# A change to a kernel

A Trainium2 kernel in Tile. Each change is traced through the code before it is run; then its result is given, and at the end why.

## The inputs

From the reference program:

~~~python
D_MODEL = 1024
BATCH = 1
SEQ = 512
DEPTH = 2
CHUNK = 64
N_META = 16
Q_BLOCK = 128
N_A = max(1, DEPTH // 2)
N_B = DEPTH - N_A
N_HEADS = 8
A_HEAD_DIM = D_MODEL // N_HEADS
A_KV_HEADS = 2
IDX_HEADS = 8
IDX_DIM = 64
TOPK_MAX = 256
A_Q = N_HEADS * A_HEAD_DIM
A_KV = A_KV_HEADS * A_HEAD_DIM
A_IDXQ = IDX_HEADS * IDX_DIM
A_SPLITS = [A_Q, A_Q + A_KV, A_Q + 2 * A_KV, A_Q + 2 * A_KV + A_IDXQ,
            A_Q + 2 * A_KV + A_IDXQ + IDX_DIM]
A_IN = A_Q + 2 * A_KV + A_IDXQ + IDX_DIM + IDX_HEADS
B_HEAD_DIM = D_MODEL // (2 * N_HEADS)
B_V_DIM = 2 * B_HEAD_DIM
B_Q = 2 * N_HEADS * B_HEAD_DIM
B_KV = 2 * N_HEADS * B_HEAD_DIM + N_HEADS * B_V_DIM
REL_BUCKETS = 32
REL_MAX_DIST = 128
D_FF = 2816
CONV_W = 3
EPS = 1e-6
NEG_INF = -1e30
FAR_CHUNK = 1 << 30
kernel_name = "yoco_dsa_diffattn_convffn_trunk"
_drawn_inputs = setup_inputs
def setup_inputs(seed: int = 0) -> dict:
    key = jax.random.key(seed)
    ks = jax.random.split(key, 26)
    f32 = jnp.float32
    def nrm(k, shape, scale):
        return jax.random.normal(k, shape, f32) * scale
    def gain(k, shape):
        return 1.0 + 0.05 * jax.random.normal(k, shape, f32)
    return {
        "x": nrm(ks[0], (BATCH, SEQ, D_MODEL), 1.0),
        "meta_tokens": nrm(ks[1], (N_META, D_MODEL), 1.0),
        "rel_table": nrm(ks[2], (REL_BUCKETS, N_HEADS), 0.5),
        "ln_attn_g": gain(ks[3], (DEPTH, D_MODEL)),
        "ln_ffn_g": gain(ks[4], (DEPTH, D_MODEL)),
        "w_in_a": nrm(ks[5], (N_A, D_MODEL, A_IN), D_MODEL ** -0.5),
        "w_o_a": nrm(ks[6], (N_A, A_Q, D_MODEL), A_Q ** -0.5),
        "qn_a": gain(ks[7], (N_A, A_HEAD_DIM)),
        "kn_a": gain(ks[8], (N_A, A_HEAD_DIM)),
        "kv_norm_g": gain(ks[9], (D_MODEL,)),
        "w_kv_b": nrm(ks[10], (D_MODEL, B_KV), D_MODEL ** -0.5),
        "kn_b": gain(ks[11], (B_HEAD_DIM,)),
        "w_q_b": nrm(ks[12], (N_B, D_MODEL, B_Q), D_MODEL ** -0.5),
        "qn_b": gain(ks[13], (N_B, B_HEAD_DIM)),
        "lam_q1": nrm(ks[14], (N_B, B_HEAD_DIM), 0.1),
        "lam_k1": nrm(ks[15], (N_B, B_HEAD_DIM), 0.1),
        "lam_q2": nrm(ks[16], (N_B, B_HEAD_DIM), 0.1),
        "lam_k2": nrm(ks[17], (N_B, B_HEAD_DIM), 0.1),
        "subln_b": gain(ks[18], (N_B, B_V_DIM)),
        "w_o_b": nrm(ks[19], (N_B, N_HEADS * B_V_DIM, D_MODEL), (N_HEADS * B_V_DIM) ** -0.5),
        "w_up": nrm(ks[20], (DEPTH, D_MODEL, 2 * D_FF), D_MODEL ** -0.5),
        "conv_w": nrm(ks[21], (DEPTH, CONV_W, 2 * D_FF), CONV_W ** -0.5),
        "conv_b": nrm(ks[22], (DEPTH, 2 * D_FF), 0.01),
        "w_down": nrm(ks[23], (DEPTH, D_FF, D_MODEL), D_FF ** -0.5),
    }
def setup_inputs(seed=0):
    import zlib
    import numpy as np
    out = dict(_drawn_inputs(seed))
    spreads = {}
    factors = {'qn_a': 4.619,
     'kn_a': 4.793,
     'lam_q1': 200.0,
     'conv_b': 4.514,
     'kn_b': 3.111,
     'qn_b': 3.179,
     'subln_b': 2.944}
    for name, (base, spread) in spreads.items():
        noise = np.random.default_rng([zlib.crc32(name.encode()), seed]).standard_normal(out[name].shape)
        drawn = base * np.exp(spread * noise) if base else spread * noise
        out[name] = __import__('jax').numpy.asarray(drawn.astype(out[name].dtype))
    for name, factor in factors.items():
        out[name] = (out[name] * factor).astype(out[name].dtype)
    return out
~~~

## The kernel

This version passes the check below. Parts that the changes do not touch are left out, as marked.

~~~python
import heapq
import math
import concourse.bass as bass
import concourse.tile as tile
from concourse import mybir
from concourse._compat import with_exitstack
from concourse.masks import make_identity
F32 = mybir.dt.float32
F32R = mybir.dt.float32r
AF = mybir.ActivationFunctionType
OP = mybir.AluOpType
PSUM = bass.MemoryType.PSUM
# ... lines 13 to 15 left out
T = 528
NM = 16
NB = 4
HN = (272, 256)
# ... lines 20 to 27 left out
C_G = 0
# ... lines 29 to 45 left out
    def tile(self, shape, dt, tag, name, bufs=None):
        return self.p.tile(shape, dt, tag=tag, name=name, bufs=self.b[tag])
class Weights:
    RAW = 3
    RING = {"w": 3, "s": 2}
    def __init__(self, nc, pool, par):
        self.nc, self.pool, self.par = nc, pool, par
        self.units, self.loads, self.raw, self.out = [], [], {}, {}
        self.loaded = self.scaled = self.ready = self.taken = self.freed = 0
        self.held = {"w": 0, "s": 0}
        self.sums, self.summed = {}, 0
        self.extra = None
    def add(self, src, n=8, m=128, g=None, lo="v", fold=None):
        self.units.append(("c", (len(self.loads),), n, m, lo))
        self.loads.append((src, n, m, g, fold))
    def add_pair(self, a, b):
        r = (len(self.loads), len(self.loads) + 1)
        for kind in ("G", "S12", "S34", "A22"):
            self.units.append((kind, r, 8, 128, "p" if kind == "A22" else "v"))
        for src in (a, b):
            self.loads.append((src, 8, 128, None, None))
    def load(self):
        src, n, m, g, fold = self.loads[self.loaded]
        raw = self.pool.tile([128, 8, 128], F32, tag="raw", name="raw", bufs=self.RAW)
        dst = raw[:, :n, :m]
        self.nc.sync.dma_start(dst if fold is None else dst.rearrange("p (a k) c -> p a k c", a=fold), src)
        self.raw[self.loaded] = raw
        self.loaded += 1
    def scale(self):
        src, n, m, g, fold = self.loads[self.scaled]
        if g is not None:
# ... lines 77 to 81 left out
    def add_up(self):
        kind, rs = self.units[self.summed][:2]
        if self.ring(kind) == "s":
            g, v = (self.raw[r] for r in rs)
            t = self.extra.tile([128, 8, 128], F32, tag="S", name="S", bufs=2)
            add = self.nc.gpsimd.tensor_tensor
            if kind == "S12":
                add(t[:, 0:4], v[:, 0:4], v[:, 4:8], op=OP.add)
                add(t[:, 4:8], t[:, 0:4], g[:, 0:4], op=OP.subtract)
                self.s2 = t[:, 4:8]
            else:
                add(t[:, 0:4], g[:, 0:4], v[:, 0:4], op=OP.subtract)
                add(t[:, 4:8], g[:, 4:8], self.s2, op=OP.subtract)
            self.sums[self.summed] = t
        self.summed += 1
    def can_add_up(self):
# ... lines 98 to 100 left out
        if self.ring(kind) == "s":
            return self.extra is not None and rs[-1] < self.scaled and len(self.sums) < 2
        return True
    def split(self):
        nc = self.nc
        kind, rs, n, m, lo = self.units[self.ready]
        ring = self.ring(kind)
        pool, tag = (self.pool, "") if ring == "w" else (self.extra, "s")
        if ring == "s":
            r = self.sums.pop(self.ready)
# ... lines 111 to 115 left out
        hi = pool.tile([128, 8, 128], F32R, tag=tag + "hi", name="hi", bufs=self.RING[ring])
        lt = pool.tile([128, 8, 128], F32R, tag=tag + "lo", name="lo", bufs=self.RING[ring])
        nc.scalar.copy(hi[:, :n, :m], r)
        eng = nc.vector if lo == "v" else nc.gpsimd
        eng.tensor_tensor(lt[:, :n, :m], r, hi[:, :n, :m].bitcast(F32), op=OP.subtract)
# ... lines 121 to 123 left out
        self.out[self.ready] = (hi, lt)
        self.held[ring] += 1
        self.ready += 1
    def can_split(self):
# ... lines 128 to 131 left out
        if ring == "s" and self.extra is None:
# ... lines 133 to 160 left out
class Trunk:
# ... lines 162 to 167 left out
    def pool(self, name, bufs=1, space=None):
        kw = {} if space is None else {"space": space}
        return self.tc.tile_pool(name=name, bufs=bufs, **kw)
    def pe(self, us):
        self.clock += us
        if self.bg is not None:
# ... lines 174 to 177 left out
    def poll(self):
        while self.later and self.later[0][0] <= self.clock:
            heapq.heappop(self.later)[2]()
        while self.bg is not None and self.credit > 0:
# ... lines 182 to 190 left out
    def fill(self, us):
        end = self.clock + us
        while self.filler is not None and self.clock < end:
            try:
                if next(self.filler) is False:
# ... lines 196 to 201 left out
    def drain(self):
        while self.filler is not None:
            c = self.clock
            self.fill(1e6)
            assert self.filler is None or self.clock > c, "filler is blocked"
    def run(self, gen):
        for _ in gen:
            self.poll()
    def mm(self, out, w, x, k, s, kw=0, kx=0, m=128, start=0, first=False, last=False):
        c0 = start if s == 0 else 0
# ... lines 212 to 215 left out
        for p, (wi, xi) in enumerate(((0, 0), (0, 1), (1, 0))):
# ... lines 217 to 219 left out
    def lin(self, x, evac, n=8, m=128, start=0, halves=(0, 1), w=None, kw=0, kx=0, done=True, tag="sp"):
        if w is None:
# ... lines 222 to 230 left out
    def halves(self, name):
        return tuple(self.ps.tile([128, 512], F32, tag="one", name=name) for _ in range(2))
# ... lines 233 to 237 left out
    def setup(self):
# ... lines 239 to 255 left out
        for s in (1, 0):
            c = slice(HO[s], HO[s] + HN[s])
# ... lines 258 to 283 left out
    def plan_weights(self):
        a, add = self.a, self.wt.add
        add(a["w_in"][16][:, :, 0:72], m=72)
        for j in range(4):
            add(a["w_in"][12 + j], lo="v" if j < 2 else "p")
        for j in range(8, 12):
            add(a["w_in"][j], lo="p")
        for j in range(8):
            add(a["w_in"][j], lo="p")
        wo = a["w_o_a"].rearrange("(a m) p k c -> a p m k c", m=2)
        for g in range(2):
            for j in range(4):
                add(wo[j][:, :, 4 * g:4 * g + 4, :], lo="p" if g == 0 else "v", fold=2)
        self.plan_ffn(0)
        for p in range(4):
            for src, j, g in self.project_order(p):
                add(a[src][j], g=C_G + 8 * g)
        for m in range(KC):
            add(a["w_o_b"][m][:, 0:6, :], n=6)
        wo = a["w_o_b"].rearrange("(a m) p k c -> a p m k c", m=4)
        for j in range(2):
            add(wo[j][:, :, 6:8, :], fold=4)
        self.plan_ffn(1)
    def project_order(self, p):
        return [("w_kv", p, 2), ("w_kv", 4 + p, 2), ("w_q", p, 3), ("w_q", 4 + p, 3),
                ("w_kv", 8 + 2 * p, 2), ("w_kv", 9 + 2 * p, 2)]
    PARTS = ((0, 6), (6, 12), (12, 17), (17, 22))
    PLAIN = 2
    def plan_ffn(self, l):
        wu, wd = self.a["w_up"][l], self.a["w_down"][l]
        for f in range(NF):
            if f < self.PLAIN:
                for e in range(2):
                    self.wt.add(wu[f + NF * e])
            else:
                self.wt.add_pair(wu[f], wu[f + NF])
            for f0, f1 in self.PARTS:
                if f == (f1 if f1 < NF else NF - 1):
                    for m in range(KC):
                        self.wt.add(wd[m][:, f0:f1, :], n=f1 - f0)
    def table(self, func, after=None):
        src = self.warm[:, 0:1] if after is None else after
        self.nc.scalar.activation(self.warm[:src.shape[0], 1:2], src, func, scale=0.0)
    def lam(self, tmp):
        nc, par = self.nc, self.par
        lam = tmp.tile([128, 4], F32, name="lam")
        junk = tmp.tile([128, 64], F32, name="junk")
        for s in range(2):
            c = C_LAM + 128 * s
            nc.vector.tensor_tensor_reduce(out=junk, in0=par[:, c:c + 64], in1=par[:, c + 64:c + 128],
                                           scale=1.0, scalar=0.0, op0=OP.mult, op1=OP.add,
                                           accum_out=lam[:, s:s + 1])
        nc.scalar.activation(lam[:, 0:2], lam[:, 0:2], AF.Exp)
        nc.vector.tensor_sub(lam[:, 2:3], lam[:, 1:2], lam[:, 0:1])
        nc.vector.tensor_scalar(self.nlam, lam[:, 2:3], 1.0, -LAM_INIT, op0=OP.mult, op1=OP.add)
    HALF_REL = ((0, 512), (512, NREL))
    def bias_table(self, ps, tmp):
        nc = self.nc
        b = ps.tile([128, 1024], F32, tag="sp", name="btab")
        for (c0, c1), oh in zip(self.HALF_REL, self.oh):
            row = tmp.tile([8, T], F32, tag="q", name="brow", bufs=16)
            n = c1 - c0
            nc.tensor.matmul(b[:8, c0:c0 + n], self.tab, oh[:, :n], start=True, stop=True)
            nc.vector.tensor_scalar(row[:, :n], b[:8, c0:c0 + n], -1.0, None, op0=OP.mult)
            nc.gpsimd.dma_start(self.nbias[:, :, c0:c1], row[:, None, :n].to_broadcast([8, 128, n]))
        self.pe(2.2)
        big = tmp.tile([64, 64], F32, name="big")
        nc.gpsimd.memset(big, BIG)
        nc.gpsimd.dma_start(
            bass.AP(tensor=self.nbias.tensor, offset=self.nbias.offset + 127 + 464,
                    ap=[[NREL - 1, 64], [128 * NREL, 8], [1, 64]]), big[:, None, :].to_broadcast([64, 8, 64]))
        nc.gpsimd.dma_start(
            self.mbias, bass.AP(tensor=self.nbias.tensor, offset=self.nbias.offset + 127 + 400,
                                ap=[[NREL - 1, 16], [128 * NREL, 8], [1, 16]]))
    def bias(self, pool, i, h, bufs):
        if i < 0:
            return self.mbias[:, h, :]
        k = n_keys(i)
        t = pool.tile([128, T], F32, tag="nb", name="nb", bufs=bufs)
        self.nc.sync.dma_start(
            t[:, :k], bass.AP(tensor=self.nbias.tensor,
                              offset=self.nbias.offset + h * 128 * NREL + 127 + 528 - k,
                              ap=[[NREL - 1, 128], [1, k]]))
        return t[:, :k]
    def xtile(self, s):
        n = HN[s] + 8 * s
        full = tuple(self.X.tile([128, 8, n], F32R, tag=f"x{w}{s}", name=f"x{w}{s}") for w in "hl")
        return tuple(t[:, :, 8 * s:] for t in full) + full
    def add_h(self, m, ps, s, start=0, whole=False):
        c0 = start if s == 0 else HO[1]
        c1 = T if s == 1 or whole else HN[0]
        self.nc.vector.tensor_tensor(self.h[m][:, c0:c1], ps[:, 240 + c0:240 + c1], self.h[m][:, c0:c1], op=OP.add)
    def norm_sum(self, tmp, s, m, start=0):
        nc = self.nc
        c0, n = (start, HN[s] - start) if s == 0 else (HO[s], HN[s])
        acc = self.acc[s][:, :n]
        if m == 0:
            nc.scalar.activation(acc, self.h[m][:, c0:c0 + n], AF.Square)
        else:
# ... lines 383 to 389 stand in the diff
        w = n // nt
        def stats():
            st = ps.tile([128, 512], F32, tag="one", name="st")
            for c in range(nt):
                nc.tensor.matmul(st[:w, 2 * c:2 * c + 2], self.acc[s][:, c * w:(c + 1) * w], self.ones,
                                 start=True, stop=True)
            r = tmp.tile([128, 16], F32, tag="nr", name="nr", bufs=2)
            nc.scalar.activation(r[:w, 0:2 * nt], st[:w, 0:2 * nt], AF.Sqrt, bias=self.eps[:w], scale=1.0 / D)
            nc.vector.reciprocal(r[:w, 8:8 + 2 * nt], r[:w, 0:2 * nt])
            self.pe(0.214 * nt)
            self.defer(0.5 * gap, lambda: apply(r))
        def apply(r):
            R = ps.tile([128, 512], F32, tag="one", name="R")
            for c in range(nt):
                nc.tensor.transpose(R[:, c * w:(c + 1) * w], r[:w, 8 + 2 * c:9 + 2 * c].to_broadcast([w, 128]),
                                    self.ident[:w, :w])
            self.pe(0.107 * nt)
            dst[s] = self.xtile(s)
            xh, xl = dst[s][:2]
            o = c0 - HO[s]
            for m in range(KC):
                xf = tmp.tile([128, T], F32, tag=self.xx[0], name="nxf", bufs=self.xx[1])
                hm = self.h[m][:, c0:c0 + n]
                if g is None:
                    nc.vector.tensor_tensor(xf[:, :n], hm, R[:, :n], op=OP.mult)
# ... lines 415 to 422 stand in the diff
        st = self.ps.tile([128, 512], F32, tag="one", name="stk")
        rhs = self.ones if groups == 1 else self.ind
        for c in range(6):
            self.nc.tensor.matmul(st[:88, 2 * c:2 * c + 2], sq[:, 88 * c:88 * (c + 1)], rhs, start=True, stop=True)
        self.pe(6 * 0.214)
        return st
    def query_stats(self, sq, rhs, blocks=range(-1, NB)):
        st = self.ps.tile([128, 512], F32, tag="one", name="stq")
        for b in blocks:
            c0, n = q_cols(b)
            c = 2 * b if b >= 0 else 8
            self.nc.tensor.matmul(st[:n, c:c + 2], sq[:, c0:c0 + n], rhs, start=True, stop=True)
        self.pe(len(blocks) * 0.214)
        return st
    def replicate(self, tmp, r, groups):
        nc = self.nc
        R = self.ps.tile([128, 1024], F32, tag="sp", name="Rk")
        if groups > 1:
            w = 128 // groups
            ex = tmp.tile([128, 6, 128], F32, tag="ex", name="ex")
            nc.gpsimd.tensor_scalar(ex[:88].rearrange("p c (g w) -> p c g w", g=groups),
                                    r[:88, :, :, None].to_broadcast([88, 6, groups, w]), 1.0, 1.0,
                                    op0=OP.mult, op1=OP.mult)
        for c in range(6):
            src = r[:88, c, 0:1].to_broadcast([88, 128]) if groups == 1 else ex[:88, c, :]
            nc.tensor.transpose(R[:, 248 + 88 * c:336 + 88 * c], src, self.ident[:88, :88])
        self.pe(6 * 0.107)
        return R[:, 248:776]
    def values(self, vp, vf, tag, dst, bufs=1):
        nc = self.nc
        vt = self.ps.tile([128, 1024], F32, tag="sp", name="vt")
        for c in range(5):
            k0, n = key_chunk(c)
            nc.tensor.transpose(vt[:n, c * 128:(c + 1) * 128], vf[:, k0:k0 + n], self.ident)
        self.pe(5 * 0.107)
        vh = vp.tile([128, 5, 128], F32R, tag=tag + "h", name="vh", bufs=bufs)
        vl = vp.tile([128, 5, 128], F32R, tag=tag + "l", name="vl", bufs=bufs)
        for n, c0, c1 in ((128, 0, 4), (16, 4, 5)):
            v = vt[:n, 128 * c0:128 * c1].rearrange("p (c d) -> p c d", d=128)
            nc.scalar.copy(vh[:n, c0:c1], v)
            nc.vector.tensor_tensor(vl[:n, c0:c1], v, vh[:n, c0:c1].bitcast(F32), op=OP.subtract)
        dst.append((vh, vl))
    def mixer_a(self):
        nc, par = self.nc, self.par
        self.xx, self.tm = ("xx", 8), ("tm", 3)
        with self.pool("ap") as ap:
            A = {"ap": ap, "ps": self.ps, "x": [None, None]}
            self.start_a(A)
            self.index_a(A)
            self.attend_a(A)
    def start_a(self, A):
        nc, ap, ps, x = self.nc, A["ap"], A["ps"], A["x"]
        wt = self.wt
        self.tab = ap.tile([32, 8], F32, name="tab")
        nc.scalar.dma_start(self.tab, self.a["table"])
        self.oh = []
        for c0, c1 in self.HALF_REL:
            self.oh.append(ap.tile([32, T], F32, tag="q", name="oh", bufs=16))
            nc.scalar.dma_start(self.oh[-1][:, :c1 - c0], self.a["onehot"][:, c0:c1])
        for s in (1, 0):
            c0, n = HO[s], HN[s]
            sq = []
            for j in range(4):
                t = ap.tile([128, 2, 272], F32, tag="q", name="nsq", bufs=16)
                nc.scalar.activation(t[:, :, :n], self.hall[:, 2 * j:2 * j + 2, c0:c0 + n], AF.Square)
                sq.append(t)
            for a, b in ((0, 1), (2, 3), (0, 2)):
                nc.vector.tensor_tensor(sq[a][:, :, :n], sq[a][:, :, :n], sq[b][:, :, :n], op=OP.add)
            nc.vector.tensor_tensor(self.acc[s], sq[0][:, 0, :n], sq[0][:, 1, :n], op=OP.add)
            self.norm(ap, s, x, C_G)
            if s == 1:
                self.flush()
                wt.pump()
        jobs = [(ps.tile([128, 1024], F32, tag="sp", name="lin"), wt.take(), m, c)
                for m, c in ((72, 0), (128, NM))]
        jobs.append((self.halves("linh"), wt.take(), 128, NM))
        self.run(self.lin_many(x, jobs, 1))
        self.flush()
        self.run(self.lin_many(x, jobs, 0))
        kp, qp, qp1 = (j[0] for j in jobs)
# ... lines 503 to 508 left out
        for b in (0, 64):
            nc.vector.tensor_tensor(klst[b:b + 64], kp[0:64, 240:768], kst[0:64].bitcast(F32), op=OP.subtract)
# ... lines 511 to 519 left out
        def evac(p):
            for e in range(2):
# ... lines 522 to 527 left out
                for u, o, n, c in parts:
                    src = u[a:a + 64, o:o + n]
                    nc.scalar.copy(t[a:a + 64, c:c + n], src)
                    nc.vector.tensor_tensor(t[b:b + 64, c:c + n], src, t[a:a + 64, c:c + n].bitcast(F32),
                                            op=OP.subtract)
                qi.append(t)
# ... lines 534 to 540 left out
    def index_a(self, A):
# ... lines 542 to 545 left out
        def kv():
            for j in range(2):
# ... lines 548 to 560 left out
                def apply(kg, r):
# ... lines 562 to 566 left out
                    nc.gpsimd.tensor_tensor(kl, kg, kh.bitcast(F32), op=OP.subtract)
                    A["k"].append((kh, kl))
# ... lines 569 to 578 left out
        for i in (3, 2, 1, 0):
            K = n_keys(i)
            W[i] = ap.tile([128, K], F32, name=f"W{i}")
            for h in range(8):
# ... lines 583 to 585 left out
                for k0, k1 in self.spans(K):
                    o = ps.tile([128, 512], F32, tag="one", name="is")[:, :k1 - k0]
# ... lines 588 to 634 left out
    def queries_a(self, A, g):
        nc, ap, ps = self.nc, A["ap"], A["ps"]
        rq = A["rq"][g] = ap.tile([128, 4, 40], F32, name=f"rq{g}")
        def evac(p, hh):
# ... lines 639 to 644 left out
            nc.vector.scalar_tensor_tensor(ql, src, self.gs[:, 0:1], qh.bitcast(F32), op0=OP.mult, op1=OP.subtract)
            A["q"].append((qh, ql))
            self.defer(1.5, lambda: stats(sq, hh))
        def stats(sq, hh):
# ... lines 649 to 651 left out
            if hh == 3:
                for n, c0, c1 in ((128, 0, 32), (16, 32, 40)):
                    v = rq[:n, :, c0:c1]
# ... lines 655 to 662 left out
    def attend_a(self, A):
# ... lines 664 to 681 left out
        def prep(j):
# ... lines 683 to 691 left out
            else:
                while A["M"][i] is None:
# ... lines 694 to 700 left out
        def score(j):
# ... lines 702 to 712 left out
            for k0, k1 in self.spans(K):
                s = ps.tile([128, 512], F32, tag="one", name="sa")[:nq, :k1 - k0]
                for p, (q, k) in enumerate(((qh, kh), (qh, kl), (ql, kh))):
# ... lines 716 to 733 left out
        def wo(g):
# ... lines 735 to 745 left out
            for a in range(3):
                if a:
                    w.append(self.wt.take())
# ... lines 749 to 755 left out
            w.append(self.wt.take())
# ... lines 757 to 763 left out
        self.after_h1 = lambda: self.norm(ap, 1, self.next_x, C_G + 8)
# ... lines 765 to 771 left out
            normalise(j - 1)
            self.fill(self.GAP_A)
        normalise(3)
        for u, (g, i) in enumerate(units):
            (c0, nq), K = q_cols(i), n_keys(i)
            chunks = [4] + list(range(i + 1))
            nch = len(chunks)
            vh, vl = A["v"][g]
            pv = None
            pend = None
            if u + 1 < len(units) and units[u + 1][0] == 1 and g == 0:
                self.drain()
                self.filler = wo(0)
            if g == 1 and u == 5:
                og[1] = [tuple(self.X.tile([128, 8, HN[s]], F32R, tag=f"x{w}{s}", name=f"x{w}{s}") for w in "hl")
                         for s in range(2)]
            for t in range(max(nch + 1, 5)):
                j = 4 * (u + 1) + t
                if t < 4:
                    prep(j + 1)
                    score(j)
                if 1 <= t <= 4:
                    normalise(j - 1)
                if pend is not None:
                    ci, c, nk, ph, pl = pend
                    if pv is None:
                        pv = ps.tile([128, 512], F32, tag="one", name="pv")
                    for p, (v, pp) in enumerate(((vh, ph), (vh, pl), (vl, ph))):
                        nc.tensor.matmul(pv[:, :4 * nq], v[:nk, c, :], pp[:nk, :, :nq],
                                         start=(ci == 0 and p == 0), stop=(ci == nch - 1 and p == 2))
                    self.pe(3 * mm_cost(4 * nq))
                    pend = None
                if t < nch:
                    c = chunks[t]
                    k0, nk = key_chunk(c)
                    pt = ps.tile([128, 4, 128], F32, tag="one", name="pt")
                    for hh in range(4):
                        nc.tensor.transpose(pt[:nk, hh, :nq], P[4 * u + hh][0][:nq, k0:k0 + nk],
                                            self.ident[:nq, :nq])
                    self.pe(4 * 0.107)
                    ph = ap.tile([128, 4, 128], F32R, tag="ph", name="ph", bufs=2)
                    pl = ap.tile([128, 4, 128], F32R, tag="pl", name="pl", bufs=2)
                    nc.scalar.copy(ph[:nk, :, :nq], pt[:nk, :, :nq])
                    nc.vector.tensor_tensor(pl[:nk, :, :nq], pt[:nk, :, :nq], ph[:nk, :, :nq].bitcast(F32),
                                            op=OP.subtract)
                    pend = (t, c, nk, ph, pl)
                elif t == nch:
                    s = int(i >= 2)
                    d0 = c0 - HO[s]
                    src = pv[:, :4 * nq].rearrange("p (h q) -> p h q", q=nq)
                    oh, ol = (z[:, 0:4, d0:d0 + nq] for z in og[g][s])
                    nc.scalar.copy(oh, src)
                    nc.vector.tensor_tensor(ol, src, oh.bitcast(F32), op=OP.subtract)
                    finished.add((g, i))
                    if u == len(units) - 1:
                        j0 = 4 * u + 3
                        self.table(AF.Sqrt, P[j0][1][:, 2:3])
                self.fill(self.GAP_A)
            if g == 1 and i == 2:
                self.filler = self.chain(self.filler, wo(1))
        self.drain()
        self.flush()
    GAP_A = 0.85
    @staticmethod
    def chain(*gens):
        for g in gens:
            if g is not None:
                yield from g
    def ffn(self, l):
        nc, par, ps = self.nc, self.par, self.ps
        st0 = 0 if l == 0 else 12
        t0 = 0 if l == 0 else NM
        n = T - t0
        wt, x = self.wt, self.next_x
        cb = C_CONV + l * 176
        cnt = [0]
        self.xx, self.tm = ("ah", 8), ("c1", 2)
        mid = (st0 + T) // 2
        N = T - mid
        with self.pool("fp") as fp:
# ... lines 852 to 876 stand in the diff
            def product(w, wk, xs, xk, c0):
                out = ps.tile([128, 512], F32, tag="one", name="pr")[:, :N]
                for k in range(4):
                    for p, (wi, xi) in enumerate(((0, 0), (0, 1), (1, 0))):
                        nc.tensor.matmul(out, w[wi][:, wk + k, :], xs[xi][:, xk + k, c0:c0 + N],
                                         start=(k == 0 and p == 0), stop=(k == 3 and p == 2))
                    self.pe(3 * mm_cost(N))
                    self.poll()
                return out
            def up_pair(f):
                def small(name):
                    return fp.tile([128, 264], F32, tag="p", name=name, bufs=8)[:, :N]
                def add(out, p, q, eng=nc.vector):
                    eng.tensor_tensor(out, p, q, op=OP.add)
                x0, x1 = x[0][2:], x[1][2:]
                ug, uv = (fp.tile([128, T], F32, tag=t, name=t, bufs=1 + (t == "uv")) for t in ("ug", "uv"))
                G = wt.take()
                P1 = product(G, 0, x0, 0, st0)
                p1 = small("p1")
                nc.scalar.copy(p1, P1)
                P2 = product(G, 4, x0, 4, st0)
                wt.done()
                add(ug[:, st0:mid], P2, p1)
                S12 = wt.take()
                P5 = product(S12, 0, TT[0], 0, 0)
                p5 = small("p5")
                nc.scalar.copy(p5, P5)
                P6 = product(S12, 4, TT[1], 0, 0)
                wt.done("s")
                u2 = small("u2")
                add(u2, P6, p1)
                u4 = small("u4")
                add(u4, u2, p5, nc.gpsimd)
                S34 = wt.take()
                P7 = product(S34, 0, TT[2], 0, 0)
                u3 = small("u3")
                add(u3, P7, u2)
                add(uv[:, mid:T], u3, p5, nc.gpsimd)
                P3 = product(S34, 4, x1, 4, mid - 264)
                wt.done("s")
                add(ug[:, mid:T], P3, u4)
                evac(ug, f, 0, 0)
                A22 = wt.take()
                P4 = product(A22, 0, TT[3], 0, 0)
                wt.done()
                add(uv[:, st0:mid], P4, u3)
                evac(uv, f, 1, 0)
            def evac(u, f, e, off=240):
                j = f + NF * e
                w0, w1, w2, b = (par[:, cb + 44 * q + j:cb + 44 * q + j + 1] for q in range(4))
                t = fp.tile([128, T], F32, tag=f"c{e}", name=f"c{e}", bufs=2)
                nc.scalar.activation(t[:, :n], u[:, off + t0:off + T], AF.Identity, bias=b, scale=w2)
                for d, w in ((1, w1), (2, w0)):
                    z = d if l == 0 else 0
                    nc.vector.scalar_tensor_tensor(t[:, z:n], u[:, off + t0 + z - d:off + T - d], w, t[:, z:n],
                                                   op0=OP.mult, op1=OP.add)
                conv[e] = t
                if e == 1:
                    c = conv[0]
                    nc.scalar.activation(c[:, :n], c[:, :n], AF.Silu)
                    nc.vector.tensor_tensor(c[:, :n], c[:, :n], t[:, :n], op=OP.mult)
                    ah = fp.tile([128, T], F32R, tag="ah", name="ah", bufs=8)
                    al = fp.tile([128, T], F32R, tag="al", name="al", bufs=8)
# ... lines 940 to 951 stand in the diff
                    u = fp.tile([128, T], F32, tag="uv", name="u", bufs=2)
                    nc.scalar.copy(u[:, st0:272], out[0][:, st0:272])
                    nc.scalar.copy(u[:, 272:T], out[1][:, 0:256])
                    evac(u, j // 2, j % 2, 0)
                else:
                    evac(out, j // 2, j % 2)
                wt.done()
            def part(t, c0, c1, o):
                return t[c0 == 272][:, 0:c1 - c0] if isinstance(t, tuple) else t[:, o:o + c1 - c0]
            def block(t, w, f, k, cols, first, last):
                for p, (wi, ai) in enumerate(((0, 0), (0, 1), (1, 0))):
                    for c0, c1, o in cols:
                        nc.tensor.matmul(part(t, c0, c1, o), w[wi][:, k, :], acts[f][ai][:, c0:c1],
                                         start=(first and p == 0), stop=(last and p == 2))
                for c0, c1, o in cols:
                    self.pe(3 * mm_cost(c1 - c0))
                self.poll()
            cols = ((272, 528, 512), (0, 272, 240)) if l == 0 else ((0, 512, 0),)
            def add(t, m, cols, squares):
                for c0, c1, o in cols:
                    hv = self.h[m][:, t0 + c0:t0 + c1]
                    nc.vector.tensor_tensor(hv, part(t, c0, c1, o), hv, op=OP.add)
                    if squares:
                        self.norm_sum(fp, int(c0 == 272), m)
            def down(f0, f1):
                last = f1 == NF
                squares = last and l == 0
                nf = f1 - f0
                def new():
                    cnt[0] += 1
                    if cnt[0] % 2:
                        t = ps.tile([128, 1024], F32, tag="sp", name="dn")
                    elif l == 1:
                        t = ps.tile([128, 512], F32, tag="one", name="dn")
                    else:
                        t = self.halves("dn")
                    return t, wt.take()
                groups = [(0, 1), (2,), (3,), (4,), (5,), (6, 7)] if last else [(m,) for m in range(KC)]
                for grp in groups:
                    tw = [new() for _ in grp]
                    passes = [[c] for c in cols] if squares and grp == (6, 7) else [cols]
                    if grp == (6, 7) and l == 1:
                        for (t, w), m in zip(tw, grp):
                            for k in range(nf):
                                block(t, w, f0 + k, k, cols, k == 0, k == nf - 1)
                            finish(t, m)
                        continue
                    for ci, cc in enumerate(passes):
                        for k in range(nf):
                            for t, w in tw:
                                block(t, w, f0 + k, k, cc, k == 0, k == nf - 1)
                        for (t, w), m in zip(tw, grp):
                            add(t, m, cc, squares)
                            if l == 1 and last:
                                nc.sync.dma_start(self.out[m * 128:(m + 1) * 128, :], self.h[m][:, NM:T])
                            if ci == len(passes) - 1:
                                wt.done()
                        if squares and grp == (6, 7) and ci == 0:
                            self.norm(fp, 1, self.next_x)
            def finish(t, m):
                add(t, m, cols, False)
                nc.sync.dma_start(self.out[m * 128:(m + 1) * 128, :], self.h[m][:, NM:T])
                wt.done()
            if l == 0:
                self.next_x = [None, None]
            sums()
            for f in range(1, NF):
                if f >= self.PLAIN:
                    up_pair(f)
                for e in range(2 if f < self.PLAIN else 0):
                    if (f, e) != (1, 0):
                        self.run(self.lin(x, lambda u, f=f, e=e: evac(u, f, e), start=st0, tag="sp"))
                for f0, f1 in self.PARTS[:-1]:
                    if f == f1:
                        down(f0, f1)
            if l == 0:
                self.table(AF.Sqrt, conv[0][:, 0:1])
            down(*self.PARTS[-1])
            self.flush()
            wt.extra = None
    def mixer_b(self):
        self.xx, self.tm = ("xx", 4), ("tm", 2)
        with self.pool("bp") as bp:
            self.bp = bp
            self.norm(bp, 0, self.next_x)
            self.xb = self.next_x
            self.unit = -1
            self.att = [{"of": None} for _ in range(4)]
            self.run(self.project(0))
            self.lam(bp)
            self.filler = self.chain(self.project(1), self.project(2), self.project(3), self.wo_first())
            self.fill(self.LEAD_B)
            self.next_x = [None, None]
            self.attend_b()
            self.finish_out(3, (0,))
            self.drain()
            self.flush()
            self.split_out(3, (0,))
            self.run(self.wo_last(0))
            for _ in range(2):
                self.wt.done()
    def project(self, p):
        nc, bp, par, x, r = self.nc, self.bp, self.par, self.xb, self.att[p]
        kg, sqs, st = {}, {}, {}
        rq = r["rq"] = bp.tile([128, 4, 20], F32, tag="rq", name="rq", bufs=2)
        rk = bp.tile([128, 3, 24], F32, tag="rk", name="rk", bufs=1)
        def evac_k(src, m):
            src = src[:, 240:768]
            kg[m] = bp.tile([128, T], F32, tag="kg", name="kg", bufs=2)
            sq = bp.tile([128, T], F32, tag="sq", name="sq", bufs=2)
            nc.scalar.activation(sq, src, AF.Square)
            nc.scalar.mul(kg[m], src, par[:, C_KB:C_KB + 1])
            self.defer(1.5, lambda: stats_k(m, sq))
        def stats_k(m, sq):
            st = self.token_stats(sq, 2)
            nc.vector.tensor_copy(rk[:88, 0, 12 * m:12 * m + 12], st[:88, 0:12])
        def evac_q(src, m):
            src = src[:, 240:768]
            sq = bp.tile([128, T], F32, tag="sq", name="sq", bufs=2)
            for e in range(2):
                a, b = 64 * e, 64 - 64 * e
                t = bp.tile([128, T], F32R, tag="qst", name="qst", bufs=6)
                gs = self.gs[a:a + 64, 1:2]
                nc.scalar.mul(t[a:a + 64], src[a:a + 64], gs)
                if e == 1:
                    nc.scalar.activation(sq, src, AF.Square)
                nc.vector.scalar_tensor_tensor(t[b:b + 64], src[a:a + 64], gs, t[a:a + 64].bitcast(F32),
                                               op0=OP.mult, op1=OP.subtract)
                r["q", m, e] = t
            self.defer(1.5, lambda: stats_q(m, sq))
        def stats_q(m, sq):
            st = self.query_stats(sq, self.ind)
            nc.vector.tensor_copy(rq[:, 3, 8 * m:8 * m + 8], st[:, 0:8])
            nc.vector.tensor_copy(rq[:16, 3, 16 + 2 * m:18 + 2 * m], st[:16, 8:10])
            if m == 1:
                roots()
        def roots():
            for n, c0, c1 in ((128, 0, 16), (16, 16, 20)):
                v = rq[:n, :, c0:c1]
                nc.scalar.activation(v[:, 0], v[:, 3], AF.Sqrt, bias=self.eps[:n], scale=1.0 / 64)
            nc.scalar.activation(rk[:88, 1], rk[:88, 0], AF.Sqrt, bias=self.eps[:88], scale=1.0 / 64)
            for n, c0, c1 in ((128, 0, 16), (16, 16, 20)):
                v = rq[:n, :, c0:c1]
                nc.vector.reciprocal(v[:, 1], v[:, 0])
            nc.vector.reciprocal(rk[:88, 2], rk[:88, 1])
            if p >= 2:
                self.finish_roots(p - 2)
            self.table(AF.Exp, rk[:88, 2, 0:1])
            for m in range(2):
                self.defer(1.5 + 2.0 * m, lambda m=m: apply_k(m))
        def apply_k(m):
# ... lines 1103 to 1106 left out
            for e in range(2):
# ... lines 1108 to 1111 left out
                nc.vector.tensor_tensor(kl[a:a + 64], kg[m][a:a + 64], t[a:a + 64].bitcast(F32), op=OP.subtract)
# ... lines 1113 to 1120 left out
        if p == 0:
            w = [self.wt.take() for _ in range(2)]
            t = [self.ps.tile([128, 1024], F32, tag="sp", name="lin") for _ in range(2)]
# ... lines 1124 to 1145 left out
    def attend_b(self):
        nc, bp, ps = self.nc, self.bp, self.ps
        units = self.UNITS
        N = len(units)
        order = [(u, i, m) for u, (p, e, s) in enumerate(units) for job in self.JOBS[s] for i, ms in job for m in ms]
        pos = {k: j for j, k in enumerate(order)}
# ... lines 1152 to 1175 left out
        def scores(u, i, ms):
# ... lines 1177 to 1184 left out
            if both:
                tile_ = ps.tile([128, 512], F32, tag="one", name="sb")
            for m in ms:
# ... lines 1188 to 1199 left out
                for k0, k1 in self.spans(K):
                    if both:
                        o = tile_[:nq, K * m:K * (m + 1)]
# ... lines 1203 to 1212 left out
                dst = r["ss"][:nq, 0, c:c + 1] if m == 0 else sm[:nq, 5:6]
                nc.scalar.activation(xx[:nq, :K], xx[:nq, :K], AF.Exp, bias=sm[:nq, w + 1:w + 2], scale=-1.0,
                                     accum_out=dst)
                xs.append(xx)
# ... lines 1217 to 1227 left out
        def open_pair(p):
            r = self.att[p]
            for _ in range(1000):
# ... lines 1231 to 1234 left out
            r["of"] = bp.tile([128, 2, T], F32, tag="of", name="of", bufs=4)
        def stage(u):
            if u >= N:
# ... lines 1238 to 1254 left out
        for _ in stage(0):
            self.fill(G)
        for u, (p, e, s) in enumerate(units):
# ... lines 1258 to 1264 left out
            for t in range(len(chunks) + 1):
                next(nxt, None)
                self.fill(0.5 * G)
                if pend is not None:
                    c, ph, pl, q0 = pend
                    nk = key_chunk(c)[1]
                    if pv is None:
                        pv = ps.tile([128, 512], F32, tag="one", name="pv")
                    for z, (v, y) in enumerate(((vh, ph), (vh, pl), (vl, ph))):
# ... lines 1274 to 1276 left out
                if t < len(chunks):
# ... lines 1278 to 1292 left out
                    nc.vector.tensor_tensor(pl[:nk, q0:n], pt[:nk, q0:n], ph[:nk, q0:n].bitcast(F32), op=OP.subtract)
# ... lines 1294 to 1297 left out
            for _ in nxt:
                self.fill(0.5 * G)
        self.unit = N
# ... lines 1301 to 1305 left out
    def finish_sums(self, p, halves=(1, 0)):
        nc, bp, r = self.nc, self.bp, self.att[p]
        of, ss = r["of"], r["ss"]
# ... lines 1309 to 1318 left out
        for n, c0, c1 in ((128, 2 * i0 + 2, 2 * i1 + 2), (16, 0, 2)):
            if n == 16 and 0 not in halves:
                continue
            v = ss[:n, :, c0:c1]
            nc.vector.scalar_tensor_tensor(v[:, 2], v[:, 0], EPS, v[:, 0], op0=OP.mult, op1=OP.mult)
            nc.vector.scalar_tensor_tensor(v[:, 2], v[:, 1], 1.0 / 128, v[:, 2], op0=OP.mult, op1=OP.add)
    def finish_roots(self, p, halves=(1, 0)):
        nc, r = self.nc, self.att[p]
        of, ss = r["of"], r["ss"]
        i0, i1 = (0 if 0 in halves else 2), (NB if 1 in halves else 2)
        for n, c0, c1 in ((128, 2 * i0 + 2, 2 * i1 + 2), (16, 0, 2)):
            if n == 16 and 0 not in halves:
                continue
            v = ss[:n, :, c0:c1]
# ... lines 1333 to 1346 left out
        for j, (s, e) in enumerate((s, e) for s in halves for e in range(2)):
            self.defer(1.5 + 0.7 * j, lambda e=e, s=s: scale(e, s))
    def split_out(self, p, halves=(1, 0)):
        nc = self.nc
        for s in halves:
            dst = self.y[s][0][:, 2 * p:2 * p + 2, :]
            src = self.att[p]["of"][:, :, HO[s]:HO[s] + HN[s]]
            nc.scalar.copy(dst, src)
            nc.gpsimd.tensor_tensor(self.y[s][1][:, 2 * p:2 * p + 2, :], src, dst.bitcast(F32), op=OP.subtract)
# ... lines 1356 to 1359 left out
    def wo_first(self):
# ... lines 1361 to 1379 left out
        self.ws = [self.wt.take() for _ in range(2)]
        yield from self.wo_last(1)
        self.norm(self.bp, 1, self.next_x, C_G + 32)
# ... lines 1383 to 1444 left out
~~~

## The check

Each version is built for the chip and then run in the instruction-level simulator with its race detector on. The run must end, and the outputs must be finite and agree with the reference within bounds. A version can fail by a data race, a semaphore race, a deadlock, NaN or inf, wrong values, a read of memory that it has not written, or a refusal by the build. The simulator fills memory that was never written with NaN and refuses most reads of bytes that still belong to an earlier tile. Tile gives a tile its slot at its first write; tiles of one tag take their slots in the order in which the code first writes them, while other ready work may be reordered; a deadlock over slots is found when the kernel is built.

## Change 1, to the kernel above

~~~diff
--- before.py
+++ after.py
@@ -383,7 +383,7 @@
             sq = tmp.tile([128, T], F32, tag=self.tm[0], name="nsq", bufs=self.tm[1])
             nc.scalar.activation(sq[:, :n], self.h[m][:, c0:c0 + n], AF.Square)
             nc.vector.tensor_tensor(acc, acc, sq[:, :n], op=OP.add)
-    def norm(self, tmp, s, dst, g=None, start=0, gap=1.0):
+    def norm(self, tmp, s, dst, g=None, start=0, gap=1.0, keep=None):
         nc, ps = self.nc, self.ps
         c0, n = (start, HN[s] - start) if s == 0 else (HO[s], HN[s])
         nt = 2 if s == 1 else 4
@@ -415,8 +415,10 @@
                 else:
                     nc.vector.scalar_tensor_tensor(xf[:, :n], hm, self.par[:, g + m:g + m + 1], R[:, :n],
                                                    op0=OP.mult, op1=OP.mult)
+                if keep is not None:
+                    keep.append(xf)
                 nc.scalar.copy(xh[:, m, o:o + n], xf[:, :n])
-                eng = nc.vector if m % 3 == 0 else nc.gpsimd
+                eng = nc.vector if m % 3 == 0 and keep is None else nc.gpsimd
                 eng.tensor_tensor(xl[:, m, o:o + n], xf[:, :n], xh[:, m, o:o + n].bitcast(F32), op=OP.subtract)
         self.defer(gap, stats)
     def token_stats(self, sq, groups):
@@ -852,25 +854,32 @@
             acts, conv = {}, {}
             wt.extra = fp
             TT = [tuple(fp.tile([128, 4, 264], F32R, name=f"T{w}{j}") for w in "hl") for j in range(4)]
+            B, xf = {}, []
+            def pair_tile(name):
+                return fp.tile([128, T], F32, tag="al", name=name, bufs=8)[:, :2 * N].rearrange("p (k c) -> p k c", k=2)
+            def join(c0, c1, o0):
+                for g in range(2):
+                    for r in range(2):
+                        if (g, r) not in B:
+                            B[g, r] = pair_tile("b")
+                        k = slice(4 * r + 2 * g, 4 * r + 2 * g + 2)
+                        hi, lo = (x[1][2 + z][:, k, c0:c1].bitcast(F32) for z in range(2))
+                        nc.gpsimd.tensor_tensor(B[g, r][:, :, o0:o0 + c1 - c0], hi, lo, op=OP.add)
             def sums():
                 for z in range(2):
                     nc.scalar.copy(x[1][2 + z][:, :, 0:8], x[0][2 + z][:, :, 264:272])
-                def tile_(tag):
-                    return fp.tile([128, T], F32, tag=tag, name="b", bufs=8)[:, :2 * N].rearrange(
-                        "p (k c) -> p k c", k=2)
+                join(mid - 264, 8, 0)
+                def sub(out, p, q):
+                    nc.vector.tensor_tensor(out, p, q, op=OP.subtract)
                 for g in range(2):
-                    b = {}
-                    for r in range(2):
-                        for c in range(2):
-                            k = slice(4 * r + 2 * g, 4 * r + 2 * g + 2)
-                            hi, lo = ((x[0][2 + z][:, k, st0:mid] if c == 0 else x[1][2 + z][:, k, mid - 264:264])
-                                      for z in range(2))
-                            t = b[r, c] = tile_("ah")
-                            (nc.vector if c else nc.gpsimd).tensor_tensor(t, hi.bitcast(F32), lo.bitcast(F32), op=OP.add)
-                    t = [tile_("al") for _ in range(4)]
-                    terms = ((b[0, 1], b[0, 0]), (b[1, 1], t[0]), (b[1, 1], b[0, 1]), (b[1, 0], t[1]))
-                    for j, (p, q) in enumerate(terms):
-                        nc.vector.tensor_tensor(t[j], p, q, op=OP.subtract)
+                    t = [pair_tile("t") for _ in range(4)]
+                    for kk in range(2):
+                        sub(t[0][:, kk], B[g, 0][:, kk], xf[2 * g + kk][:, :N])
+                    sub(t[1], B[g, 1], t[0])
+                    for kk in range(2):
+                        sub(t[3][:, kk], xf[4 + 2 * g + kk][:, :N], t[1][:, kk])
+                    sub(t[2], B[g, 1], B[g, 0])
+                    for j in range(4):
                         hi, lo = (TT[j][z][:, 2 * g:2 * g + 2, :N] for z in range(2))
                         nc.scalar.copy(hi, t[j])
                         nc.vector.tensor_tensor(lo, t[j], hi.bitcast(F32), op=OP.subtract)
@@ -940,12 +949,13 @@
                     nc.scalar.copy(ah[:, :n], c[:, :n])
                     nc.vector.tensor_tensor(al[:, :n], c[:, :n], ah[:, :n].bitcast(F32), op=OP.subtract)
                     acts[f] = (ah, al)
-            self.norm(fp, 0, x, C_G + 8 * (1 if l == 0 else 4), st0)
+            self.norm(fp, 0, x, C_G + 8 * (1 if l == 0 else 4), st0, keep=xf)
             first = [(ps.tile([128, 1024], F32, tag="sp", name="lin"), wt.take(), 128, st0) for _ in range(2)]
             first.append((self.halves("linh"), wt.take(), 128, st0))
             wt.pump()
             self.run(self.lin_many(x, first, 1))
             self.flush()
+            join(8, 264, 272 - mid)
             self.run(self.lin_many(x, first, 0))
             for j, (out, *_) in enumerate(first):
                 if isinstance(out, tuple):
~~~

### Trace

1. The hunks in order.
- `norm` gains `keep=None`.
- In `apply`, `keep.append(xf)` retains each `xf` (tag `self.xx[0]`). With `keep` set, every low part is subtracted on gpsimd.
- In `ffn`: `B, xf`; `pair_tile` on tag "al", bufs 8; `join` fills four `B` tiles on gpsimd from `x[1]`; `sums` takes the first-half operands from `xf` and places `t` on "al". The old `b` tiles on "ah" are gone.
- The `norm(fp, 0, ...)` call passes `keep=xf`; `join(8, 264, 272 - mid)` is added after the flush and before the half-0 `lin_many`.

2. Column indices. For l = 0, st0 = 0, mid = (0 + 528)//2 = 264 and N = 264. For l = 1, st0 = 12, mid = 270 and N = 258. `join(8, 264, 272 - mid)` writes B columns 8..264 (l = 0) or 2..258 (l = 1). `join(mid - 264, 8, 0)` writes 0..8 or 0..2. The two cover exactly N columns, and `B[g, r]` is created once through the `if (g, r) not in B` test. Source columns 0:8 of `x[1]` are written by the two `nc.scalar.copy(x[1][2 + z][:, :, 0:8], ...)` lines before the second join reads them. Columns 8:264 are the normalised half 1, already consumed by `lin_many(x, first, 1)`. No unwritten read here.

3. Does `xf[...][:, :N]` name the old operand? In `norm` with s = 0, c0 = start = st0 and n = 272 - st0, giving 272 or 260 columns, both at least N. `xf` column 0 is token st0, as was `x[0][2 + z][:, k, st0:mid]`. The list index is m, so `xf[2*g + kk]` is r = 0 and `xf[4 + 2*g + kk]` is r = 1, matching k = 4r + 2g + kk. `xf` is the fp32 value that hi + lo approximates.

4. The algebra. Old terms were t0 = b01 - b00, t1 = b11 - t0, t2 = b11 - b01, t3 = b10 - t1. The new lines give t0 = B[g,0] - xf, t1 = B[g,1] - t0, t3 = xf - t1 and t2 = B[g,1] - B[g,0]. Identical; t[3] is written before t[2], but only t[1] feeds it. Values agree.

5. Legality. `join` on gpsimd has SBUF inputs and an SBUF output; the Trainium skill forbids that engine only PSUM. The gpsimd low part in `norm` reads `xf` and `xh`, both SBUF. `sub` on vector also has SBUF operands throughout. A pair tile uses 2N = 528 or 516 columns of T = 528. Nothing is refused on these grounds.

6. The "ah" ring. `ffn` sets `self.xx, self.tm = ("ah", 8), ("c1", 2)`, so each `xf` in this norm takes an "ah" tile out of 8 slots. KC is 8: D = 1024 is held as eight 128-row blocks, and `xf` is indexed up to 4 + 2 + 1 = 7. The kept tiles therefore fill all eight slots, xf[0]..xf[7]. Formerly each was free after its low-part subtract; now each has one more reader, a `sub` inside `sums()`.

Question: is "ah" first written again before those readers appear in the code?

7. Order of code after the flush: `join(8, ...)`, `lin_many(x, first, 0)`, then `for j, (out, *_) in enumerate(first)`. For j = 0 this gives `evac(out, 0, 0)`; for j = 1, `evac(out, 0, 1)`. With e = 1, `evac` makes `ah = fp.tile(... tag="ah", bufs=8)` and writes it with `nc.scalar.copy(ah[:, :n], c[:, :n])`. That is the ninth "ah" tile. `sums()` comes later, just before `for f in range(1, NF)`. So the ninth tile needs a slot while all eight `xf` tiles still owe reads.

8. Being later in the code does not alone make a deadlock, since ready work may be reordered. Could the scheduler run the `sub` on `xf[0]` first and free a slot? Its line is `sub(t[0][:, kk], B[g, 0][:, kk], xf[2 * g + kk][:, :N])`. That is the first write of `t[0]`, a tile of tag "al".

First writes on "al" in code order:
- 1 to 4: B[0,0], B[0,1], B[1,0], B[1,1], in `join(8, ...)`.
- 5: `al` of f = 0, by `nc.vector.tensor_tensor(al[:, :n], c[:, :n], ah[:, :n].bitcast(F32), op=OP.subtract)` in `evac`.
- 6: t[0] of g = 0.

Tiles of one tag get their first writes in code order, so number 6 waits for number 5.

9. Number 5 reads `ah` of f = 0, so it follows the scalar copy into that tile. The copy needs a slot from "ah". That slot comes free only when an `xf` has had its last reader. The readers are:
- xf[0], xf[1]: the sub into t[0], g = 0, which is "al" tile 6;
- xf[4], xf[5]: the sub into t[3], g = 0, a later "al" tile that also depends on t[1] and so t[0];
- xf[2], xf[3], xf[6], xf[7]: the same for g = 1, later still.

No `xf` escapes these reads. The cycle is: ah(f=0) write, waits for release of some xf, waits for t[0] write, waits for al(f=0) first write, waits for ah(f=0) write.

10. Could another "ah" slot exist? Both `norm` and `evac` ask for 8 bufs on this tag from `fp`, and `norm` receives `fp` as `tmp`. The old `b` tiles, the other user, are gone and came later anyway. Could `apply` run under another tag? The tag is read when `apply` runs. It was deferred inside `ffn` after `self.xx` was set, and must run before `lin_many(x, first, 0)` reads x[0]. So the tag is "ah" for all eight.

11. Did the earlier code have this cycle? There, each `xf` was last read by the low-part subtract in `apply`, before the ninth tile. Then ah(f=0) held one slot and the `b` tiles, four per g, used the remaining seven in turn. No `b` read stood between an `xf` and its release. The change itself makes the loop.

12. The "al" count alone: four B plus al(f=0) leave three slots. t[0], t[1], t[3] take them, and t[2] would take the slot of t[0] after its `lo` subtract. That can proceed, so "al" closes by itself; only the coupling with "ah" blocks.

13. Other placements: `self.norm(fp, 1, self.next_x)` inside `down` passes no `keep`, so its `xf` tiles are released as before. The gpsimd accesses are to tiles that Tile tracks, so the printed lines show no race.

14. Weighing: indices, algebra, initialisation and operand placement hold. The slot cycle of steps 7 to 9 is met in the first `ffn(0)` on every schedule, because first-write order on "al" bars the only reordering that could free an "ah" slot. The forecast is that the build finds a deadlock over slots.

Verdict before the run: it deadlocks (chance of passing: 4 in 100).

### Result

The version deadlocked.

~~~text
DeadlockException: Deadlock detected!
Tile ah_3650 (needed by I-3652, InstTensorCopy from kernel.py::949) is waiting for a slot of tag 'ah' (without tag= or offset=, a tile's tag is its name) of pool 'fp' (bufs=8); all of that tag's slots are held by nxf_3477, nxf_3481, nxf_3485, nxf_3489, nxf_3493, nxf_3497, nxf_3501, nxf_3505.
Tile hi_3851 (needed by I-3853, InstTensorCopy from kernel.py::118) is waiting for a slot of tag 'shi' of pool 'fp' (bufs=2); all of that tag's slots are held by hi_3658, hi_3662.
Tile hi_3924 (needed by I-3926, InstTensorCopy from kernel.py::118) is waiting for a slot of tag 'hi' (without tag= or offset=, a tile's tag is its name) of pool 'weights' (bufs=3); all of that tag's slots are held by hi_3681, hi_3788, hi_3900.
Tile raw_4039 (needed by I-4040, InstDMACopy from kernel.py::71) is waiting for a slot of tag 'raw' (without tag= or offset=, a tile's tag is its name) of pool 'weights' (bufs=3); all of that tag's slots are held by raw_3685, raw_3892, raw_3904.
Tile S_3894 (needed by I-3895, InstTensorTensor from kernel.py::89) is waiting for a slot of tag 'S' (without tag= or offset=, a tile's tag is its name) of pool 'fp' (bufs=2); all of that tag's slots are held by S_3668, S_3671.
If the tiles on a line above must be live at the same time, raise bufs= for their tag or give some of them another tag.
  line 1451, in kernel: with tile.TileContext(nc) as tc:
~~~

## Trying a fix

Steps 7 to 9 found this: ah_3650 at kernel.py::949 is the first activation's high part, and nxf_3477 to nxf_3505 are the eight kept tiles awaiting `sums()`. The shi, hi, raw and S waits likely follow. Calling `sums()` before the `evac` loop puts the releasing reads first.

~~~diff
--- before.py
+++ after.py
@@ -958,4 +958,5 @@
             join(8, 264, 272 - mid)
             self.run(self.lin_many(x, first, 0))
+            sums()
             for j, (out, *_) in enumerate(first):
                 if isinstance(out, tuple):
@@ -1025,5 +1026,4 @@
             if l == 0:
                 self.next_x = [None, None]
-            sums()
             for f in range(1, NF):
                 if f >= self.PLAIN:
~~~

"al" now sees four B tiles, then t[0], t[1], t[3], t[2] of g = 0: exactly eight. The next t tiles reuse slots whose readers need no later "al" or "ah" tile. All xf reads then precede the ninth "ah" write. `sums()` needs only x, xf and B, already available. No tile or tag is added, so space is unchanged. The remaining risk is a second fault, in weight slots or values, hidden by the first. Chance of passing: 88 in 100.

The patched version passed the check.

The run confirms that the build completes and that values and races pass the simulator's check; the patched version was not run on a chip. It does not isolate each waiting tag. The patch cures the fault and keeps the whole change. It gives up one freedom: `al` of f = 0 now takes its first "al" write after four `B` and eight `t` tiles. It is not the only possible mend: a ninth "ah" slot, or a new tag for the `t` tiles, would also break the cycle, but either of these takes more SBUF, and the printed lines do not show whether that fits.

## Why change 1 failed

The rule that decides the case is stated with the check: tiles of one tag are first written in the order of the code. A scheduler free to reorder ready work therefore still cannot give `t[0]` its "al" slot ahead of `al` of f = 0, which stands before it. Before the change, the low-part subtract in `apply` was the last read of each `xf`, so the "ah" ring emptied without waiting for `sums()`.

On a chip. The build stops while the instructions are being ordered, so no program exists and nothing reaches a chip.

The trace in hindsight. Steps 7 to 9 decided it, and they hold. The message confirms the "ah" leg but does not print the "al" leg, which is read from the code; the pass of the patched version, which only moves `sums()`, bears out that the order was the fault.

Step 12 holds as well: `evac(out, 0, 1)` makes the only `al` before `sums()`, so five "al" tiles precede `t[0]`, and the count on that tag alone does not block.

To carry over. When a change keeps ring tiles alive for a later reader, check whether another tile of that tag is first written before that reader in the code with no slot left for it, and whether the reader must wait in any way for that tile. Here it did so through its own output, which sits on a tag whose earlier tile in code order is computed from the waiting one.
